# A change to a kernel

A Trainium2 kernel in Tile for eight cores. Each change is traced through the code before it is run; then its result is given, and at the end why.

## The inputs

From the reference program:

~~~python
D_MODEL = 1024
BATCH = 1
SEQ = 256
DEPTH = 2
N_HEADS = 8
HEAD_DIM = 64
QK_WIDTH = 2 * N_HEADS * HEAD_DIM
V_WIDTH = N_HEADS * 2 * HEAD_DIM
Q_BLOCK = 128
ATTN_SCALE = HEAD_DIM ** -0.5
CONV_WIDTH = 31
D_FF = 3584
N_EXPERTS = 8
TOP_K = 2
PLE_DIM = 256
N_EVEN = (DEPTH + 1) // 2
N_ODD = DEPTH // 2
NORM_EPS = 1e-6
LN_EPS = 1e-5
kernel_name = 'hybrid_diffattn_conformer_moe_ple'
~~~

## The kernel

This version passes the check below. Parts that the changes do not touch are left out, as marked.

~~~python
from concourse import mybir
import concourse.bass as bass
from concourse import dve_ops
C8 = ("core_a", "core_b", "hbm")
BF = mybir.dt.bfloat16
HF = mybir.dt.float16
I32 = mybir.dt.int32
U32 = mybir.dt.uint32
F32 = mybir.dt.float32
AF = mybir.ActivationFunctionType
OP = mybir.AluOpType
AX = mybir.AxisListType
GROUPS = [list(range(8))]
def input_shard_spec():
    return {
        "p": (None, None, C8, None),
        "conv_w_dw": (None, None, C8),
        "conv_b_dw": (None, C8),
# ... lines 19 to 26 left out
def kernel(tc, ins, outs):
    nc = tc.nc
    V, A, P, T, S = nc.vector, nc.scalar, nc.gpsimd, nc.tensor, nc.sync
    def dep(inst, on):
        tc.add_manual_dep(
            inst.ins, on.ins.name,
            mybir.DependencyInfo(mybir.DependencyClass.Sync, mybir.DependencyReason.DATA),
            reason="load after send",
# ... lines 35 to 41 stand in the diff
        YB = [ybp.tile([128, 512], F32, name=f"yb{i}") for i in range(4)]
        pid = S.partition_id()
# ... lines 44 to 65 stand in the diff
        S.dma_start(out=wo[:], in_=ins["attn_w_o"][0])
        x0 = sb.tile([128, 256], BF, name="x0")
        for j in range(4):
            S.dma_start(out=x0[32 * j:32 * j + 32, :], in_=ins["x"][0][bass.ds(pid * 32, 32), j * 256:(j + 1) * 256])
        g4_ = wk.tile([128, 2064], BF, name="g4", tag="ydst")
# ... lines 71 to 90 stand in the diff
            if gate_dep[0] is not None:
                dep(i, gate_dep[0])
        NB = 4
        W = []
        for i in range(NB):
            wg_ = sb.tile([128, 8 * 448 + 64], BF, name=f"wg{i}")
            wu_ = sb.tile([128, 8 * 448 + 64], BF, name=f"wu{i}")
            wd_ = sb.tile([128, 4, 1024], BF, name=f"wd{i}")
            P.memset(wg_[:, 3584:3648], 0.0)
            P.memset(wu_[:, 3584:3648], 0.0)
            P.memset(wd_[64:128, 3, :], 0.0)
            W.append((wg_, wu_, wd_))
        def load_ff(w, g, u, d, parts="gud"):
            wg, wu, wd = w
            if "g" in parts:
                load(wg[:, 0:3584].rearrange("p (k f) -> p k f", k=8), g.rearrange("(k p) f -> p k f", p=128))
            if "u" in parts:
                load(wu[:, 0:3584].rearrange("p (k f) -> p k f", k=8), u.rearrange("(k p) f -> p k f", p=128))
# ... lines 109 to 126 stand in the diff
                        pattern=[[-1, 128]], channel_multiplier=1)
        idh = sb.tile([128, 128], HF, name="idh")
        V.tensor_copy(out=idh[:], in_=ident[:])
        idf = sb.tile([128, 128], F32, name="idf")
        V.tensor_copy(out=idf[:], in_=ident[:])
        mask = sb.tile([128, 256], BF, name="mask")
        V.memset(mask[:], 0.0)
        P.affine_select(out=mask[:, 128:256], in_=mask[:, 128:256], compare_op=OP.is_ge, fill=-1e30, base=0,
                        pattern=[[-1, 128]], channel_multiplier=1)
        onesf = sb.tile([1, 128], F32, name="onesf")
        V.memset(onesf[:], 1.0)
        onesb = sb.tile([1, 128], BF, name="onesb")
# ... lines 139 to 144 stand in the diff
            t = sb.tile([n, 128], BF, name=nm)
            P.memset(t[:], 1.0)
            P.affine_select(out=t[:], in_=t[:], compare_op=OP.is_ge, fill=0.0, base=0, pattern=[[1, 128]],
                            channel_multiplier=-w)
            P.affine_select(out=t[:], in_=t[:], compare_op=OP.is_ge, fill=0.0, base=w - 1, pattern=[[-1, 128]],
                            channel_multiplier=w)
            return t
        iota = sb.tile([128, 513], HF, name="iota")
        P.iota(iota[:], pattern=[[1, 513]], base=0, channel_multiplier=0, allow_small_or_imprecise_dtypes=True)
        tri = sb.tile([128, 128], BF, name="tri")
        P.memset(tri[:], 1.0)
        P.affine_select(out=tri[:], in_=tri[:], compare_op=OP.is_gt, fill=0.0, base=0, pattern=[[1, 128]],
                        channel_multiplier=-1)
        ones = sb.tile([128, 128], BF, name="ones")
        P.memset(ones[:], 1.0)
# ... lines 160 to 162 left out
        V.tensor_reduce(out=e32[:], in_=idf[:].rearrange("p (j t) -> p t j", j=4), axis=AX.X, op=OP.add)
        m4 = sb.tile([128, 4, 32], F32, name="m4")
        V.tensor_scalar(out=m4[:], in0=e32[:].unsqueeze(1).to_broadcast([128, 4, 32]), scalar1=1.0 / 1024, scalar2=None, op0=OP.mult)
        e16 = sb.tile([128, 16], F32, name="e16")
        V.tensor_reduce(out=e16[:], in_=idf[:].rearrange("p (r t) -> p t r", r=8), axis=AX.X, op=OP.add)
        m8 = sb.tile([128, 8, 16], F32, name="m8")
        V.tensor_scalar(out=m8[:], in0=e16[:].unsqueeze(1).to_broadcast([128, 8, 16]), scalar1=1.0 / 1024, scalar2=None, op0=OP.mult)
        def sel(val, nm):
            t = sb.tile([128, 2, 32], BF, name=nm)
            V.memset(t[:], 0.0)
            for h in range(2):
                V.tensor_scalar(out=t[:, h, h * 16:(h + 1) * 16], in0=e16[:], scalar1=val, scalar2=None, op0=OP.mult)
            return t
        sel1 = sel(1.0, "sel1")
        selA = sel(16.0, "selA")
        def rsqrt(out, in_):
# ... lines 179 to 198 stand in the diff
            A.activation(out=junk[:], in_=x_all[:, b, :], func=AF.Square, accum_out=ss[:, b:b + 1])
        rs = wk.tile([128, 2], F32, name="rs")
# ... lines 201 to 218 stand in the diff
        A.activation(out=le[:], in_=ls[:], func=AF.Exp)
# ... lines 220 to 270 stand in the diff
            V.scalar_tensor_tensor(out=at[:, 0:n], in0=pe[:, 1, 0:n], scalar=rl[:, 1:2], in1=pe[:, 0, 0:n],
                                   op0=OP.mult, op1=OP.add)
            ap_ = ps([128, 2, 128], HF)
# ... lines 274 to 279 stand in the diff
        T.matmul(oTp[:, 128:256], lhsT=vv[:, 1, :], rhs=aT[:, 1, 128:256], start=False, stop=True)
        oT = sb.tile([128, 256], HF, name="oT")
        V.tensor_scalar(out=oT[:].rearrange("p (h s t) -> p s h t", h=2, s=8),
                        in0=oTp[:].rearrange("p (s h t) -> p s h t", s=8, h=2), scalar1=gs8[:, 0:1], scalar2=None, op0=OP.mult)
        osq = sb.tile([128, 256], BF, name="osq")
        A.activation(out=osq[:].rearrange("p (h s t) -> p s h t", h=2, s=8),
                     in_=oTp[:].rearrange("p (s h t) -> p s h t", s=8, h=2), func=AF.Square)
# ... lines 287 to 296 stand in the diff
                                                     rearrange="R (S t) h d -> S (R t) h d")
                gate_dep[0] = cc.last_trigger
                cc.wait_inc(cc.sems[0], inc, acquire=[dst[:]])
        def allgather(dst, src):
            with tc.collective(replica_groups=GROUPS, shared_outs=[dst[:]], sems=1) as cc:
                inc = cc.remote_dma_broadcast_einops(dst[:], src[:], remote_sem=cc.sems[0],
                                                     repeat="R (h t) d -> S (R t) h d", sizes={"h": 2})
                gate_dep[0] = cc.last_trigger
                cc.wait_inc(cc.sems[0], inc, acquire=[dst[:]])
        def reduce_q(ydst, s):
            xp = ps([128, 256])
            for j in range(4):
                for h in range(2):
                    T.matmul(xp[32 * j:32 * j + 32, :], lhsT=s[:, h, :], rhs=ydst[:, h, j * 256:(j + 1) * 256],
                             start=(h == 0), stop=(h == 1), tile_position=(0, 32 * j))
            return xp
        ysrc = wk.tile([128, 2, 1024], HF, name="ysrc", tag="ysrc")
        for h in range(2):
            for n in range(2):
                yp = ps([128, 512])
                T.matmul(yp[:], lhsT=oT[:, h * 128:(h + 1) * 128], rhs=wo[:, n * 512:(n + 1) * 512], start=True, stop=True)
                if n == 0:
# ... lines 319 to 334 stand in the diff
            T.matmul(gp_[:], lhsT=sel4[:], rhs=g4[:, 2 * i:2 * i + 2, :], start=True, stop=True)
            A.copy(out=gq[:, 2 * i:2 * i + 2, :], in_=gp_[:])
        lnp_ = ps([128, 2, 128])
# ... lines 338 to 343 stand in the diff
        def token_rstd(x):
            j_ = wk.tile([128, 256], BF, name="sqj")
            s1 = wk.tile([128, 1], F32, name="s1")
            A.activation(out=j_[:], in_=x[:], func=AF.Square, accum_out=s1[:])
            mp = ps([128, 1])
            T.matmul(mp[:], lhsT=m4[:].rearrange("p j t -> p (j t)"), rhs=s1[:], start=True, stop=True)
            r1 = wk.tile([128, 1], F32, name="r1")
            V.tensor_scalar(out=r1[:], in0=mp[:], scalar1=1e-6, scalar2=None, op0=OP.add)
            r2 = wk.tile([128, 1], F32, name="r2")
            rsqrt(r2[:], r1[:])
            return r2
        def ple_e(i):
            pp = ps([128, 2, 32], BF)
            for k in range(2):
                T.transpose(pp[:, k, :], p_own[:, i, k * 128:(k + 1) * 128], ident[0:32, 0:32])
            pT = wk.tile([128, 2, 32], BF, name="pT")
            V.tensor_copy(out=pT[:], in_=pp[:])
            ep = ps([128, 256])
            for j in range(4):
                for k in range(2):
                    T.matmul(ep[32 * j:32 * j + 32, :], lhsT=pT[:, k, :], rhs=wproj[:, i, k, j * 256:(j + 1) * 256],
                             start=(k == 0), stop=(k == 1), tile_position=(0, 32 * j))
            e_ = wk.tile([128, 256], F32, name="e_", tag="fa")
            V.tensor_scalar(out=e_[:], in0=ep[:], scalar1=1.0, scalar2=None, op0=OP.mult)
            r = token_rstd(e_)
            eh = sb.tile([128, 256], F32, name=f"eh{i}")
            V.scalar_tensor_tensor(out=eh[:], in0=e_[:], scalar=r[:, 0:1], in1=gq[:, PLE0 + i, :], op0=OP.mult, op1=OP.mult)
            V.tensor_scalar(out=eh[:], in0=eh[:], scalar1=0.5, scalar2=None, op0=OP.mult)
            return eh
        def normq(x, g, dt, r=None):
            r = r or token_rstd(x)
            h = wk.tile([128, 256], dt, name="hq" + str(dt)[-4:])
            V.scalar_tensor_tensor(out=h[:], in0=x[:], scalar=r[:, 0:1], in1=gq[:, g, :], op0=OP.mult, op1=OP.mult)
            return h
        def to_rows(h, dst, idn):
            for n in range(2):
                tp = ps([32, 512])
                for jj in range(2):
                    j = 2 * n + jj
                    T.matmul(tp[:, jj * 256:(jj + 1) * 256], lhsT=idn[:, 32 * j:32 * j + 32], rhs=h[:], start=True, stop=True)
                if n == 0:
                    V.tensor_copy(out=dst[:, 0:512], in_=tp[:])
                else:
                    A.copy(out=dst[:, 512:1024], in_=tp[:])
        def gather_T(src, dt, idn):
            hT = wk2.tile([128, 8, 256], dt, name="hT", tag="xs")
            for k2 in range(4):
                pt = ps([128, 2, 256], dt)
                for kk in range(2):
                    k = k2 * 2 + kk
                    for h in range(2):
                        T.transpose(pt[:, kk, h * 128:(h + 1) * 128], src[:, h, k * 128:(k + 1) * 128], idn[:])
                if k2 % 2 == 0:
                    V.tensor_copy(out=hT[:, k2 * 2:k2 * 2 + 2, :], in_=pt[:])
                else:
                    A.copy(out=hT[:, k2 * 2:k2 * 2 + 2, :], in_=pt[:])
            return hT
        h1s = wk.tile([32, 1024], HF, name="h1s", tag="hs")
        to_rows(normq(x1, FFN0, HF), h1s, idh)
# ... lines 403 to 409 stand in the diff
            wg, wu, wd = w
            act = wk2.tile([128, 4, 256], HF, name="act")
            for c, (f0, fn) in enumerate(FC):
                gp = ps([128, 256])
                up = ps([128, 256])
                for k in range(8):
                    T.matmul(gp[0:fn, :], lhsT=wg[:, k * 448 + f0:k * 448 + f0 + fn], rhs=hT[:, k, :], start=(k == 0), stop=(k == 7))
                for k in range(8):
                    T.matmul(up[0:fn, :], lhsT=wu[:, k * 448 + f0:k * 448 + f0 + fn], rhs=hT[:, k, :], start=(k == 0), stop=(k == 7))
                sl = wk2.tile([128, 256], F32, name="sl")
                A.activation(out=sl[0:fn, :], in_=gp[0:fn, :], func=AF.Silu)
                V.scalar_tensor_tensor(out=act[0:fn, c, :], in0=sl[0:fn, :], scalar=1.0 / 16, in1=up[0:fn, :],
                                       op0=OP.mult, op1=OP.mult)
            yp = YB
# ... lines 424 to 427 left out
                                 rhs=wd[0:fn, c, n * 512:(n + 1) * 512], start=(c == 0), stop=(c == 3))
            return yp
        def reduce_scatter(yp, dt, s):
            ysrc = wk.tile([128, 2, 1024], dt, name="ysrc", tag="ysrc")
            ydst = wk.tile([128, 2, 1024], dt, name="ydst", tag="ydst")
            for h in range(2):
                V.tensor_copy(out=ysrc[:, h, 0:512], in_=yp[h * 2][:])
# ... lines 435 to 442 stand in the diff
        xp = reduce_scatter(yp, HF, selA)
        load_e(1, "gu")
        x2 = wk.tile([128, 256], F32, name="x2", tag="xb")
        V.tensor_tensor(out=x2[:], in0=xp[:], in1=x1[:], op=OP.add)
        def q_matmul(xT, w):
            zp = ps([128, 256])
            for k in range(8):
# ... lines 450 to 453 left out
        def q_T(h, dt, idn):
            tp = ps([128, 2, 128], dt)
            for b in range(2):
                T.transpose(tp[:, b, :], h[:, b * 128:(b + 1) * 128], idn[:])
            xT = wk.tile([128, 4, 2, 32], dt, name="xT" + str(dt)[-4:])
            V.tensor_copy(out=xT[:].rearrange("p j b t -> p b j t"), in_=tp[:].rearrange("p b (j t) -> p b j t", j=4))
            return xT[:].rearrange("p j b t -> p (j b) t")
        def ple(i, x, w, eh, name, tag):
            zp = q_matmul(q_T(normq(x, GATE0 + i, HF), HF, idh), w)
            z = wk.tile([128, 256], F32, name="z", tag="fa")
            A.activation(out=z[:], in_=zp[:], func=AF.Tanh, scale=0.5)
            y = wk.tile([128, 256], F32, name=name, tag=tag)
            V.scalar_tensor_tensor(out=y[:], in0=z[:], scalar=1.0, in1=eh[:], op0=OP.add, op1=OP.mult)
            V.tensor_tensor(out=y[:], in0=y[:], in1=x[:], op=OP.add)
            return y
        x3 = ple(0, x2, gate0, eh0, "x3", "xa")
        h3s = wk.tile([32, 1024], HF, name="h3s", tag="hs")
        to_rows(normq(x3, MIX1, HF), h3s, idh)
        h3a = wk.tile([128, 2, 1024], HF, name="h3a", tag="ydst")
        allgather(h3a, h3s)
        load_e(1, "d")
        load_e(2, "gu")
        h3T = gather_T(h3a, HF, idh)
        dps = ps([128, 32], BF)
# ... lines 478 to 485 stand in the diff
        V.tensor_scalar(out=bgh[:], in0=vt[:, 11:12], scalar1=0.5, scalar2=None, op0=OP.mult)
        unat = sb.tile([128, 30 + 256], HF, name="unat")
        V.memset(unat[:, 0:30], 0.0)
        ap1 = ps([128, 256])
        gp1 = ps([128, 256])
        for j, pp in ((1, gp1), (0, ap1)):
            for k in range(8):
                T.matmul(pp[:], lhsT=pw1[:, k, j * 128:(j + 1) * 128], rhs=h3T[:, k, :], start=(k == 0), stop=(k == 7))
        tg = wk.tile([128, 256], F32, name="tg", tag="fa")
        A.activation(out=tg[:], in_=gp1[:], func=AF.Tanh, scale=0.5, bias=bgh[:, 0:1])
        a1 = wk.tile([128, 256], F32, name="a1", tag="fb")
        V.tensor_scalar(out=a1[:], in0=ap1[:], scalar1=vt[:, 10:11], scalar2=None, op0=OP.add)
        for h in range(2):
            V.scalar_tensor_tensor(
                out=unat[:, 30:286].rearrange("p (s h t) -> p s h t", s=8, h=2)[:, :, h, :],
                in0=tg[:, h * 128:(h + 1) * 128].rearrange("p (s t) -> p s t", s=8), scalar=1.0,
                in1=a1[:, h * 128:(h + 1) * 128].rearrange("p (s t) -> p s t", s=8), op0=OP.add, op1=OP.mult)
        cp = ps([128, 256])
        for k in range(31):
            T.matmul(cp[:], lhsT=diag[:, k, :], rhs=unat[:, k:k + 256], start=(k == 0), stop=(k == 30))
        cT = sb.tile([128, 2, 128], HF, name="cT")
        V.tensor_scalar(out=cT[:].rearrange("p h (s t) -> p s h t", s=8),
                        in0=cp[:].rearrange("p (s h t) -> p s h t", s=8, h=2),
                        scalar1=vt[:, 9:10], scalar2=None, op0=OP.add)
        c_src = sb.tile([128, 2, 128], HF, name="c_src")
        c_dst = sb.tile([128, 2, 128], HF, name="c_dst")
        csp = ps([128, 2, 128], HF)
        for h in range(2):
            T.transpose(csp[:, h, :], cT[:, h, :], idh[:])
# ... lines 515 to 521 stand in the diff
        for h in range(2):
            A.activation(out=cj[:], in_=c_dst[:, h, :], func=AF.Square, accum_out=st[:, 1, h:h + 1])
        lnp = ps([128, 2, 2])
        T.matmul(lnp[:], lhsT=m8[:].rearrange("p r t -> p (r t)"), rhs=st[:], start=True, stop=True)
        ln = sb.tile([128, 4, 2], F32, name="ln")
        V.tensor_copy(out=ln[:, 0, :], in_=lnp[:, 0, :])
        V.scalar_tensor_tensor(out=ln[:, 1, :], in0=ln[:, 0, :], scalar=-1.0, in1=ln[:, 0, :], op0=OP.mult, op1=OP.mult)
        V.scalar_tensor_tensor(out=ln[:, 1, :], in0=lnp[:, 1, :], scalar=1e-5, in1=ln[:, 1, :], op0=OP.add, op1=OP.add)
        rsqrt(ln[:, 2, :], ln[:, 1, :])
        un = wk.tile([128, 2, 128], F32, name="un", tag="fa")
        for h in range(2):
            V.tensor_scalar(out=un[:, h, :], in0=c_dst[:, h, :], scalar1=ln[:, 0, h:h + 1], scalar2=ln[:, 2, h:h + 1],
                            op0=OP.subtract, op1=OP.mult)
        V.tensor_tensor(out=un[:], in0=un[:], in1=lnq[:, 0:1, :].to_broadcast([128, 2, 128]), op=OP.mult)
        V.tensor_tensor(out=un[:], in0=un[:], in1=lnq[:, 1:2, :].to_broadcast([128, 2, 128]), op=OP.add)
        sw = wk.tile([128, 2, 128], HF, name="sw")
        A.activation(out=sw[:], in_=un[:], func=AF.Silu)
        swp = ps([128, 2, 128], HF)
        for h in range(2):
            T.transpose(swp[:, h, :], sw[:, h, :], idh[:])
        swT = wk.tile([128, 8, 2, 16], HF, name="swT")
        V.tensor_copy(out=swT[:].rearrange("p r h t -> p h r t"), in_=swp[:].rearrange("p h (r t) -> p h r t", r=8))
        x3b = wk.tile([128, 256], F32, name="x3b", tag="fb")
        V.tensor_tensor(out=x3b[:], in0=x3[:], in1=gq[:, BPW2, :], op=OP.add)
        x4p = q_matmul(swT[:].rearrange("p r h t -> p r (h t)"), pw2)
        x4 = wk.tile([128, 256], F32, name="x4", tag="xb")
        V.tensor_tensor(out=x4[:], in0=x4p[:], in1=x3b[:], op=OP.add)
        wrf = sb.tile([128, 8, 8], F32, name="wrf")
        A.copy(out=wrf[:], in_=wr[:])
        brp = ps([32, 8])
        T.matmul(brp[:], lhsT=onesb[:, 0:32], rhs=br[:], start=True, stop=True)
        brb = sb.tile([32, 8], F32, name="brb")
        V.tensor_copy(out=brb[:], in_=brp[:])
        h4f = normq(x4, FFN1, F32)
        h4b = wk.tile([128, 256], BF, name="h4b")
        A.copy(out=h4b[:], in_=h4f[:])
# ... lines 558 to 562 left out
        to_rows(h4b, h4s, ident)
        lg = sb.tile([32, 8], F32, name="lg")
        V.tensor_tensor(out=lg[:], in0=rp[:], in1=brb[:], op=OP.add)
        mx = sb.tile([32, 8], F32, name="mx")
        V.max(out=mx[:], in_=lg[:])
        w12 = sb.tile([32, 3], F32, name="w12")
        V.tensor_tensor(out=w12[:, 2:3], in0=mx[:, 0:1], in1=mx[:, 1:2], op=OP.subtract)
        A.activation(out=w12[:, 2:3], in_=w12[:, 2:3], func=AF.Tanh, scale=0.5)
        V.tensor_scalar(out=w12[:, 0:1], in0=w12[:, 2:3], scalar1=0.5, scalar2=0.5, op0=OP.mult, op1=OP.add)
        V.tensor_scalar(out=w12[:, 1:2], in0=w12[:, 2:3], scalar1=-0.5, scalar2=0.5, op0=OP.mult, op1=OP.add)
        ixu = sb.tile([32, 8], U32, name="ixu")
        V.max_index(out=ixu[:], in_max=mx[:], in_values=lg[:])
        ixf = sb.tile([32, 2], F32, name="ixf")
        V.tensor_copy(out=ixf[:], in_=ixu[:, 0:2])
        g1 = sb.tile([32, 8], F32, name="g1")
        V.tensor_scalar(out=g1[:], in0=iota[0:32, 0:8], scalar1=ixf[:, 0:1], scalar2=w12[:, 0:1], op0=OP.is_equal, op1=OP.mult)
        g2 = sb.tile([32, 8], F32, name="g2")
        V.tensor_scalar(out=g2[:], in0=iota[0:32, 0:8], scalar1=ixf[:, 1:2], scalar2=w12[:, 1:2], op0=OP.is_equal, op1=OP.mult)
        V.tensor_tensor(out=h4s[:, 1024:1032], in0=g1[:], in1=g2[:], op=OP.add)
        h4a = wk.tile([128, 2, 1032], BF, name="h4a", tag="ydst")
        allgather(h4a, h4s)
        load_e(3)
        gates = h4a[:, :, 1024:1032]
        m = sb.tile([128, 2, 8], BF, name="m")
        V.tensor_scalar(out=m[:], in0=gates, scalar1=0.0, scalar2=None, op0=OP.is_gt)
        cn8 = ps([8, 1])
        for h in range(2):
            T.matmul(cn8[:], lhsT=m[:, h, :], rhs=ones[:, 0:1], start=(h == 0), stop=(h == 1))
        cntp = ps([128, 8])
        for h in range(2):
            T.matmul(cntp[:], lhsT=ones[:], rhs=m[:, h, :], start=(h == 0), stop=(h == 1))
        posp = ps([128, 2, 8])
# ... lines 595 to 597 left out
        V.tensor_copy(out=cn8s[:], in_=cn8[:])
        cnb = sb.tile([8, 128], BF, name="cnb")
        V.tensor_scalar(out=cnb[:], in0=ones[0:8, :], scalar1=cn8s[:, 0:1], scalar2=None, op0=OP.mult)
# ... lines 601 to 603 left out
        V.tensor_scalar(out=ci[:, 0:8], in0=cntp[0:1, :], scalar1=1.0, scalar2=None, op0=OP.max)
        V.tensor_copy(out=ci[:, 8:16], in_=offp[0:1, :])
        posm = sb.tile([128, 2, 8], F32, name="posm")
        V.scalar_tensor_tensor(out=posm[:], in0=posp[:], scalar=1.0, in1=m[:], op0=OP.add, op1=OP.mult)
        WHY = "column sums of a 256-row 0/1 matrix with at most two ones in a row"
# ... lines 609 to 615 left out
        class Shapes:
            pass
# ... lines 618 to 625 left out
        def shape_regs(e):
            sh = []
            for eng, vals, full in ((T, cT_, False), (V, cV_, True), (A, cA_, True)):
                r = Shapes()
                shapes(eng, r, vals, full, e)
                sh.append(r)
            return sh
        SH = {}
        yT_ = wk.tile([128, 6144], BF, name="yT", tag="early")
        yT = yT_[:].rearrange("p (k s) -> p k s", k=8)
        G = sb.tile([128, 4, 256], BF, name="G")
        def moe_gather(e):
            SH[e] = shape_regs(e)
            rT, rV, rA = SH[e]
            pe_ = wk2.tile([128, 2, 256], BF, name="pe_")
            for h in range(2):
                V.tensor_scalar(out=pe_[:, h, :], in0=iota[:, 1:257], scalar1=posm[:, h, e:e + 1], scalar2=None, op0=OP.is_equal)
            xs = wk2.tile([128, 8, 256], BF, name="xs")
            for k2 in range(4):
                xp_ = ps([128, 2, 256])
                for kk in range(2):
                    k = 2 * k2 + kk
                    for h in range(2):
                        T.matmul(xp_[:, kk, :].shape_from_register(rT.s1), lhsT=h4a[:, h, k * 128:(k + 1) * 128],
                                 rhs=pe_[:, h, :].shape_from_register(rT.s1), start=(h == 0), stop=(h == 1))
                o_, i_ = xs[:, 2 * k2:2 * k2 + 2, :], xp_[:]
                if k2 % 2 == 0:
                    V.tensor_copy(out=o_.shape_from_register(rV.s2), in_=i_.shape_from_register(rV.s2))
                else:
                    A.activation(out=o_.shape_from_register(rA.s2), in_=i_.shape_from_register(rA.s2), func=AF.Copy)
            return xs
        def moe_act(e, xs):
            wg, wu, _ = ew[e]
            rT, rV, rA = SH[e]
            act = wk2.tile([128, 4, 256], BF, name="acte", tag="act")
            for c in range(4):
# ... lines 662 to 666 left out
                sl = wk2.tile([128, 256], F32, name="sl")
                A.activation(out=sl[:].shape_from_register(rA.s1), in_=gu[:, 0, :].shape_from_register(rA.s1), func=AF.Silu)
                V.custom_op(dve_ops.TENSOR_MUL_SAT, out=act[:, c, :].shape_from_register(rV.s1),
                            in0=sl[:].shape_from_register(rV.s1), in1=gu[:, 1, :].shape_from_register(rV.s1),
                            s0=3.3e38, s1=-3.3e38)
            return act
        def moe_down(e, act):
            wd = ew[e][2]
            rT, rV, rA = SH[e]
            for m2 in range(4):
                yp_ = YB[m2][:].rearrange("p (a b) -> p a b", a=2)
# ... lines 678 to 683 left out
                o_ = yT[:, 2 * m2:2 * m2 + 2, bass.ds(r.off, 256)]
# ... lines 685 to 687 left out
                else:
                    A.activation(out=o_, in_=i_, func=AF.Copy)
        def combine_weights():
            sl8 = sb.tile([128, 2, 8], F32, name="sl8")
            V.tensor_tensor(out=sl8[:], in0=offp[:].unsqueeze(1).to_broadcast([128, 2, 8]), in1=m[:], op=OP.mult)
            V.tensor_tensor(out=sl8[:], in0=sl8[:], in1=posm[:], op=OP.add)
            hl = sb.tile([128, 2, 4], F32, name="hl")
            V.tensor_reduce(out=hl[:, :, 0:1], in_=sl8[:], axis=AX.X, op=OP.max)
            V.tensor_reduce(out=hl[:, :, 1:2], in_=sl8[:], axis=AX.X, op=OP.add)
            V.tensor_tensor(out=hl[:, :, 1], in0=hl[:, :, 1], in1=hl[:, :, 0], op=OP.subtract)
            gw = sb.tile([128, 2, 8], F32, name="gw")
            V.tensor_tensor(out=gw[:], in0=sl8[:], in1=hl[:, :, 0:1].to_broadcast([128, 2, 8]), op=OP.is_equal)
            V.tensor_tensor(out=gw[:], in0=gw[:], in1=gates, op=OP.mult)
            V.tensor_reduce(out=hl[:, :, 2:3], in_=gw[:], axis=AX.X, op=OP.add)
            V.tensor_reduce(out=hl[:, :, 3:4], in_=gates, axis=AX.X, op=OP.add)
            V.tensor_tensor(out=hl[:, :, 3], in0=hl[:, :, 3], in1=hl[:, :, 2], op=OP.subtract)
            gt = wk.tile([128, 2, 2, 512], BF, name="gt", tag="ysrc")
            for h in range(2):
                for i in range(2):
                    V.tensor_scalar(out=gt[:, h, i, :], in0=iota[:, 1:513], scalar1=hl[:, h, i:i + 1],
                                    scalar2=hl[:, h, 2 + i:3 + i], op0=OP.is_equal, op1=OP.mult)
            for b2 in range(2):
                gp_ = ps([128, 2, 256])
                for bb in range(2):
                    b = 2 * b2 + bb
                    for h in range(2):
                        for i in range(2):
                            T.matmul(gp_[:, bb, h * 128:(h + 1) * 128], lhsT=gt[:, h, i, b * 128:(b + 1) * 128], rhs=ident[:],
                                     start=(i == 0), stop=(i == 1))
                V.tensor_copy(out=G[:, 2 * b2:2 * b2 + 2, :], in_=gp_[:])
# ... lines 718 to 733 stand in the diff
            for k in range(8):
                T.transpose(tp[:, k * 128:(k + 1) * 128], yT[:, k, b * 128:(b + 1) * 128], ident[:])
            yt = wk2.tile([128, 1024], BF, name="yt", tag="act")
            V.tensor_copy(out=yt[:, 0:512], in_=tp[:, 0:512])
            A.copy(out=yt[:, 512:1024], in_=tp[:, 512:1024])
            for h in range(2):
                for n in range(2):
                    T.matmul(yp[h * 2 + n][:], lhsT=G[:, b, h * 128:(h + 1) * 128], rhs=yt[:, n * 512:(n + 1) * 512],
# ... lines 742 to 744 left out
        V.tensor_tensor(out=x5[:], in0=xp[:], in1=x4[:], op=OP.add)
        x6 = ple(1, x5, gate1, eh1, "x6", "xb")
        x6b = wk.tile([128, 256], BF, name="x6b")
        V.tensor_copy(out=x6b[:], in_=x6[:])
        o6 = wk.tile([32, 1024], BF, name="o6", tag="hs")
        to_rows(x6b, o6, ident)
        o_all = wk.tile([128, 2, 1024], BF, name="o_all", tag="ydst")
        allgather(o_all, o6)
        ov = outs[0][0].rearrange("(r h t) d -> h r t d", r=8, h=2)
        for h in range(2):
            S.dma_start(out=ov[h], in_=o_all[:, h, :])
~~~

## The check

Each version is built for the chip and then run in the instruction-level simulator with its race detector on. The run must end, and the outputs must be finite and agree with the reference within bounds. A version can fail by a data race, a semaphore race, a deadlock, NaN or inf, wrong values, a read of memory that it has not written, or a refusal by the build. The simulator fills memory that was never written with NaN and refuses most reads of bytes that still belong to an earlier tile. Tile gives a tile its slot at its first write; tiles of one tag take their slots in the order in which the code first writes them, while other ready work may be reordered; a deadlock over slots is found when the kernel is built. The race detector takes semaphore waits and drains, with what follows from them, as order. Queue order serves between TensorE's matmuls and transposes, except in the row-tile case below; on another engine it does not order a compute instruction's write after an earlier compute instruction's read, whatever the distance. It also counts as data races, when nothing orders them, two engines on one PSUM bank and 32-partition quadrant, reads included; two matmuls from different row tiles of one tiling mode into one bank and quadrant; and two Pool instructions in which different Q7 cores both read or both write the same 16 partitions, the cores being counted from each operand's start partition. A wait on an engine's compute instruction covers its earlier compute instructions. Most reads of SBUF or PSUM bytes last written under another tensor's name are refused, padding included.

## Change 1, to the kernel above

~~~diff
--- before.py
+++ after.py
@@ -35,7 +35,6 @@
         )
     with tc.sbuf_pool(name="sb", bufs=1) as sb, tc.sbuf_pool(name="wk", bufs=1) as wk, \
             tc.sbuf_pool(name="wk2", bufs=2) as wk2, \
-            tc.sbuf_pool(name="sq", bufs=2) as sqp, \
             tc.psum_pool(name="ps", bufs=4) as psp, tc.psum_pool(name="yb", bufs=1) as ybp:
         def ps(shape, dt=F32):
             return psp.tile(shape, dt, name="ps", tag="ps")
@@ -44,22 +43,24 @@
         early = wk.tile([128, 6144], BF, name="early", tag="early")
         x_all = early[:, 0:2048].rearrange("p (b d) -> p b d", b=2)
         wqkv = early[:, 2048:5120].rearrange("p (k c) -> p k c", k=8)
-        S.dma_start(out=x_all, in_=ins["x"][0].rearrange("(b p) d -> p b d", p=128))
+        xs_ = ins["x"][0].rearrange("(b p) d -> p b d", p=128)
         wq_src = ins["attn_w_qkv"][0].rearrange("(k p) c -> p k c", p=128)
+        vec = sb.tile([16, 128], BF, name="vec")
+        row = sb.tile([1, 6, 128], BF, name="row")
+        A.preload_act_table_set("natural_log_exp_and_others")
+        S.dma_start(out=x_all[:, 0, :], in_=xs_[:, 0, :])
+        V.memset(vec[:], 0.0)
+        A.dma_start(out=vec[0:8, :], in_=ins["mix_norm_g"][0:1, :].rearrange("l (c p) -> (l c) p", p=128))
+        S.dma_start(out=x_all[:, 1, :], in_=xs_[:, 1, :])
         for j in range(3):
             S.dma_start(out=wqkv[:, :, j * 128:(j + 1) * 128],
                         in_=wq_src[:, :, bass.ds(pid * 128 + j * 1024, 128)])
-        vec = sb.tile([16, 128], BF, name="vec")
-        V.memset(vec[:], 0.0)
-        A.dma_start(out=vec[0:8, :], in_=ins["mix_norm_g"][0:1, :].rearrange("l (c p) -> (l c) p", p=128))
-        A.dma_start(out=vec[8:9, :], in_=ins["attn_g_sub"][:, :])
-        A.dma_start(out=vec[9:10, :], in_=ins["conv_b_dw"][:, :])
-        row = sb.tile([1, 2, 128], BF, name="row")
         A.dma_start(out=row[:, 0, :], in_=ins["attn_g_q"][:, :, :].rearrange("o c d -> o (c d)"))
         A.dma_start(out=row[:, 1, :], in_=ins["attn_g_k"][:, :, :].rearrange("o c d -> o (c d)"))
-        lam_in = sb.tile([1, 4, 64], BF, name="lam_in")
         for j, nm in enumerate(("attn_lam_q1", "attn_lam_k1", "attn_lam_q2", "attn_lam_k2")):
-            A.dma_start(out=lam_in[:, j, :], in_=ins[nm][:, :])
+            S.dma_start(out=row[:, 2 + j, 0:64], in_=ins[nm][:, :])
+        S.dma_start(out=vec[8:9, :], in_=ins["attn_g_sub"][:, :])
+        S.dma_start(out=vec[9:10, :], in_=ins["conv_b_dw"][:, :])
         S.dma_start(out=vec[10:12, :],
                     in_=ins["conv_b_pw1"][0].rearrange("(two c) -> two c", two=2)[:, bass.ds(pid * 128, 128)])
         wo = wk.tile([128, 1024], BF, name="wo", tag="hs")
@@ -71,20 +72,16 @@
         g4 = g4_[0:4, 0:2048].rearrange("j (v c) -> j v c", v=8)
         FFN0, FFN1, GATE0, GATE1, PLE0, PLE1, MIX1, BPW2 = range(8)
         for i, nm in ((0, "ffn_norm_g"), (2, "ple_gate_norm_g"), (4, "ple_norm_g")):
-            A.dma_start(out=g4[:, i:i + 2, :], in_=ins[nm][:, :].rearrange("l (j c) -> j l c", j=4))
-        A.dma_start(out=g4[:, 6, :], in_=ins["mix_norm_g"][1].rearrange("(j c) -> j c", j=4))
-        A.dma_start(out=g4[:, 7, :], in_=ins["conv_b_pw2"][0].rearrange("(j c) -> j c", j=4))
+            S.dma_start(out=g4[:, i:i + 2, :], in_=ins[nm][:, :].rearrange("l (j c) -> j l c", j=4))
+        S.dma_start(out=g4[:, 6, :], in_=ins["mix_norm_g"][1].rearrange("(j c) -> j c", j=4))
+        S.dma_start(out=g4[:, 7, :], in_=ins["conv_b_pw2"][0].rearrange("(j c) -> j c", j=4))
         ln8 = sb.tile([8, 2, 128], BF, name="ln8")
-        A.dma_start(out=ln8[:, 0, :], in_=ins["conv_ln_g"][0].rearrange("(r c) -> r c", r=8))
-        A.dma_start(out=ln8[:, 1, :], in_=ins["conv_ln_b"][0].rearrange("(r c) -> r c", r=8))
+        S.dma_start(out=ln8[:, 0, :], in_=ins["conv_ln_g"][0].rearrange("(r c) -> r c", r=8))
+        S.dma_start(out=ln8[:, 1, :], in_=ins["conv_ln_b"][0].rearrange("(r c) -> r c", r=8))
         p_own = sb.tile([32, 2, 256], BF, name="p_own")
-        A.dma_start(out=p_own[:], in_=ins["p"][:, 0].rearrange("l t d -> t l d"))
         dw_in = sb.tile([31, 128], BF, name="dw_in")
-        A.dma_start(out=dw_in[:], in_=ins["conv_w_dw"][0])
         wr = sb.tile([128, 8, 8], BF, name="wr")
-        A.dma_start(out=wr[:], in_=ins["moe_w_router"][0].rearrange("(k p) e -> p k e", p=128))
         br = sb.tile([1, 8], BF, name="br")
-        A.dma_start(out=br[:], in_=ins["moe_b_router"][:, :])
         gate_dep = [None]
         def load(out, in_):
             i = S.dma_start(out=out, in_=in_)
@@ -109,18 +106,25 @@
             if "d" in parts:
                 load(wd[:, 0:3, :], d[0:384, :].rearrange("(c p) n -> p c n", p=128))
                 load(wd[0:64, 3, :], d[384:448, :])
-        def load_sq(src, nm):
-            t = sqp.tile([128, 8, 1024], BF, name=nm, tag="sq")
+        SQ = [sb.tile([128, 8192], BF, name=f"sq{i}") for i in range(2)]
+        wd4 = sb.tile([128, 4, 1024], BF, name="wd4")
+        P.memset(wd4[64:128, 3, :], 0.0)
+        def load_sq(src, t):
+            v = t[:].rearrange("p (k c) -> p k c", k=8)
             sr = src.rearrange("(k p) c -> p k c", p=128)
             for h in range(2):
-                load(t[:, h * 4:h * 4 + 4, :], sr[:, h * 4:h * 4 + 4, :])
-            return t
-        ew = {e: W[(e + 1) % NB] for e in range(8)}
+                load(v[:, h * 4:h * 4 + 4, :], sr[:, h * 4:h * 4 + 4, :])
+            return v
+        ew = dict(zip(range(8), (W[1], W[2], W[3], W[0], (SQ[1][:, 0:3648], SQ[1][:, 3648:7296], wd4), W[1], W[2], W[3])))
         def load_e(e, parts="gud"):
             load_ff(ew[e], ins["moe_w_gate"][0, e], ins["moe_w_up"][0, e], ins["moe_w_down"][0, e], parts)
         ffw = W[0]
         load_ff(ffw, ins["ffn_w_gate"][0], ins["ffn_w_up"][0], ins["ffn_w_down"][0])
-        gate0 = load_sq(ins["ple_w_gate"][0], "gate0")
+        S.dma_start(out=p_own[:], in_=ins["p"][:, 0].rearrange("l t d -> t l d"))
+        S.dma_start(out=dw_in[:], in_=ins["conv_w_dw"][0])
+        S.dma_start(out=wr[:], in_=ins["moe_w_router"][0].rearrange("(k p) e -> p k e", p=128))
+        S.dma_start(out=br[:], in_=ins["moe_b_router"][:, :])
+        gate0 = load_sq(ins["ple_w_gate"][0], SQ[0])
         ident = sb.tile([128, 128], BF, name="ident")
         V.memset(ident[:], 0.0)
         P.affine_select(out=ident[:], in_=ident[:], compare_op=OP.not_equal, fill=1.0, base=0,
@@ -139,6 +143,8 @@
         V.memset(onesb[:], 1.0)
         inv128 = sb.tile([128, 1], BF, name="inv128")
         V.memset(inv128[:], 1.0 / 128)
+        eps6 = sb.tile([128, 1], F32, name="eps6")
+        V.memset(eps6[:], 1e-6)
         mhalf = sb.tile([128, 4], F32, name="mhalf")
         V.memset(mhalf[:], -0.5)
         def blocks(n, w, nm):
@@ -179,20 +185,18 @@
             n, m = in_.shape
             P.tensor_tensor(out=out, in0=in_, in1=mhalf[0:n, 0:m], op=OP.pow)
         vps = ps([128, 16], BF)
-        T.transpose(vps[:], vec[:], ident[0:16, 0:16])
+        T.transpose(vps[:, 0:8], vec[0:8, :], ident[0:8, 0:8])
         vt = sb.tile([128, 16], F32, name="vt")
-        V.tensor_copy(out=vt[:], in_=vps[:])
+        V.tensor_copy(out=vt[:, 0:8], in_=vps[:, 0:8])
         hT = wk2.tile([128, 8, 256], HF, name="hT", tag="xs")
-        for k2 in range(2):
-            pt = ps([128, 4, 256], BF)
-            for kk in range(4):
-                k = k2 * 4 + kk
-                for h in range(2):
-                    T.transpose(pt[:, kk, h * 128:(h + 1) * 128], x_all[:, h, k * 128:(k + 1) * 128], ident[:])
-                if kk % 2 == 0:
-                    V.tensor_scalar(out=hT[:, k, :], in0=pt[:, kk, :], scalar1=vt[:, k:k + 1], scalar2=None, op0=OP.mult)
-                else:
-                    A.activation(out=hT[:, k, :], in_=pt[:, kk, :], func=AF.Copy, scale=vt[:, k:k + 1])
+        for b in range(2):
+            pt = ps([128, 8, 128], BF)
+            for k in range(8):
+                T.transpose(pt[:, k, :], x_all[:, b, k * 128:(k + 1) * 128], ident[:])
+            V.tensor_tensor(out=hT[:, 0:4, b * 128:(b + 1) * 128], in0=pt[:, 0:4, :],
+                            in1=vt[:, 0:4].unsqueeze(2).to_broadcast([128, 4, 128]), op=OP.mult)
+            for k in range(4, 8):
+                A.activation(out=hT[:, k, b * 128:(b + 1) * 128], in_=pt[:, k, :], func=AF.Copy, scale=vt[:, k:k + 1])
         ss = wk.tile([128, 2], F32, name="ss")
         junk = wk.tile([128, 1024], BF, name="junk", tag="ysrc")
         for b in range(2):
@@ -201,18 +205,52 @@
         V.tensor_scalar(out=rs[:], in0=ss[:], scalar1=1.0 / 1024, scalar2=1e-6, op0=OP.mult, op1=OP.add)
         ems = wk.tile([128, 2], F32, name="ems")
         V.tensor_scalar(out=ems[:], in0=rs[:], scalar1=1e-6, scalar2=None, op0=OP.mult)
+        def lnexp(out, in_, **kw):
+            A.activation(out=out, in_=in_, func=AF.Ln, **kw)
+            A.activation(out=out, in_=out, func=AF.Exp, scale=-0.5)
         rs2 = wk.tile([128, 2], F32, name="rs2")
-        rsqrt(rs2[:], rs[:])
+        lnexp(rs2[:], rs[:])
         gq1 = wk.tile([1, 128], F32, name="gq1")
         V.scalar_tensor_tensor(out=gq1[:], in0=row[:, 0, :], scalar=0.125, in1=row[:, 1, :], op0=OP.mult, op1=OP.mult)
         gqp = ps([128, 128])
         T.matmul(gqp[:], lhsT=onesf[:], rhs=gq1[:], start=True, stop=True)
         gqk = sb.tile([128, 128], F32, name="gqk")
         V.tensor_copy(out=gqk[:], in_=gqp[:])
-        gs8 = sb.tile([128, 1], F32, name="gs8")
-        V.tensor_scalar(out=gs8[:], in0=vt[:, 8:9], scalar1=0.8, scalar2=None, op0=OP.mult)
+        qkT = sb.tile([128, 2, 256], HF, name="qkT")
+        vv = sb.tile([128, 2, 128], HF, name="vv")
+        qps = []
+        for b in range(2):
+            qp = ps([128, 384])
+            for k in range(8):
+                T.matmul(qp[:], lhsT=hT[:, k, b * 128:(b + 1) * 128], rhs=wqkv[:, k, :], start=(k == 0), stop=(k == 7))
+            qps.append(qp)
+        r4s, qns = [], []
+        for b in range(2):
+            sq = wk2.tile([128, 256], F32, name="sqqk", tag="sl")
+            A.activation(out=sq[:], in_=qps[b][:, 0:256], func=AF.Square)
+            s4 = wk2.tile([128, 4], F32, name="s4")
+            V.tensor_reduce(out=s4[:], in_=sq[:].rearrange("p (c d) -> p c d", c=4), axis=AX.X, op=OP.add)
+            r4 = wk2.tile([128, 4], F32, name="r4")
+            lnexp(r4[:], s4[:], scale=1.0 / 64, bias=ems[:, b:b + 1])
+            r4s.append(r4)
+        for b in range(2):
+            qp, r4 = qps[b], r4s[b]
+            qn = wk2.tile([128, 4, 64], HF, name="qn")
+            for c in range(2):
+                V.scalar_tensor_tensor(out=qn[:, c, :], in0=qp[:, c * 64:(c + 1) * 64], scalar=r4[:, c:c + 1],
+                                       in1=gqk[:, c * 64:(c + 1) * 64], op0=OP.mult, op1=OP.mult)
+            V.tensor_tensor(out=qn[:, 2:4, :], in0=qp[:, 128:256].rearrange("p (c d) -> p c d", c=2),
+                            in1=r4[:, 2:4].unsqueeze(2).to_broadcast([128, 2, 64]), op=OP.mult)
+            A.activation(out=vv[:, b, :], in_=qp[:, 256:384], func=AF.Copy, scale=rs2[:, b:b + 1])
+            tp = ps([128, 2, 128], HF)
+            for j in range(2):
+                T.transpose(tp[:, j, :], qn[:, 2 * j:2 * j + 2, :].rearrange("p c d -> p (c d)"), idh[:])
+            if b == 0:
+                V.tensor_copy(out=qkT[:, :, b * 128:(b + 1) * 128], in_=tp[:])
+            else:
+                A.copy(out=qkT[:, :, b * 128:(b + 1) * 128], in_=tp[:])
         lp = wk.tile([1, 2, 64], F32, name="lp")
-        V.tensor_tensor(out=lp[:], in0=lam_in[:, 0::2, :], in1=lam_in[:, 1::2, :], op=OP.mult)
+        V.tensor_tensor(out=lp[:], in0=row[:, 2:6:2, 0:64], in1=row[:, 3:6:2, 0:64], op=OP.mult)
         ls = wk.tile([1, 2], F32, name="ls")
         V.tensor_reduce(out=ls[:], in_=lp[:], axis=AX.X, op=OP.add)
         le = wk.tile([1, 2], F32, name="le")
@@ -220,51 +258,36 @@
         nl = wk.tile([1, 1], F32, name="nl")
         V.tensor_tensor(out=nl[:], in0=le[:, 1:2], in1=le[:, 0:1], op=OP.subtract)
         V.tensor_scalar(out=nl[:], in0=nl[:], scalar1=-0.2, scalar2=None, op0=OP.add)
+        aT = sb.tile([128, 2, 256], HF, name="aT")
+        sps, rls, pes = [], [], []
+        for b in range(2):
+            n = 128 * (b + 1)
+            sp = ps([128, 2, 256])
+            for c in range(2):
+                T.matmul(sp[:, c, 0:n], lhsT=qkT[c * 64:(c + 1) * 64, 0, b * 128:(b + 1) * 128],
+                         rhs=qkT[c * 64:(c + 1) * 64, 1, 0:n], start=True, stop=False)
+                T.matmul(sp[:, c, 0:n], lhsT=ident[:], rhs=mask[:, 256 - n:256], start=False, stop=True)
+            sps.append(sp)
+        nlam = sb.tile([128, 1], F32, name="nlam")
         lam_ps = ps([128, 1])
         T.matmul(lam_ps[:], lhsT=onesf[:], rhs=nl[:], start=True, stop=True)
-        nlam = sb.tile([128, 1], F32, name="nlam")
         V.tensor_copy(out=nlam[:], in_=lam_ps[:])
-        qkT = sb.tile([128, 2, 256], HF, name="qkT")
-        vv = sb.tile([128, 2, 128], HF, name="vv")
-        for b in range(2):
-            qp = ps([128, 384])
-            for k in range(8):
-                T.matmul(qp[:], lhsT=hT[:, k, b * 128:(b + 1) * 128], rhs=wqkv[:, k, :], start=(k == 0), stop=(k == 7))
-            sq = wk.tile([128, 256], F32, name="sqqk", tag="fa")
-            A.activation(out=sq[:], in_=qp[:, 0:256], func=AF.Square)
-            A.activation(out=vv[:, b, :], in_=qp[:, 256:384], func=AF.Copy, scale=rs2[:, b:b + 1])
-            s4 = wk.tile([128, 4], F32, name="s4")
-            V.tensor_reduce(out=s4[:], in_=sq[:].rearrange("p (c d) -> p c d", c=4), axis=AX.X, op=OP.add)
-            V.tensor_scalar(out=s4[:], in0=s4[:], scalar1=1.0 / 64, scalar2=ems[:, b:b + 1], op0=OP.mult, op1=OP.add)
-            r4 = wk.tile([128, 4], F32, name="r4")
-            rsqrt(r4[:], s4[:])
-            qn = wk2.tile([128, 4, 64], HF, name="qn")
-            for c in range(2):
-                V.scalar_tensor_tensor(out=qn[:, c, :], in0=qp[:, c * 64:(c + 1) * 64], scalar=r4[:, c:c + 1],
-                                       in1=gqk[:, c * 64:(c + 1) * 64], op0=OP.mult, op1=OP.mult)
-            V.tensor_tensor(out=qn[:, 2:4, :], in0=qp[:, 128:256].rearrange("p (c d) -> p c d", c=2),
-                            in1=r4[:, 2:4].unsqueeze(2).to_broadcast([128, 2, 64]), op=OP.mult)
-            tp = ps([128, 2, 128], HF)
-            for j in range(2):
-                T.transpose(tp[:, j, :], qn[:, 2 * j:2 * j + 2, :].rearrange("p c d -> p (c d)"), idh[:])
-            A.copy(out=qkT[:, :, b * 128:(b + 1) * 128], in_=tp[:])
-        aT = sb.tile([128, 2, 256], HF, name="aT")
         for b in range(2):
             n = 128 * (b + 1)
-            sp = [ps([128, 256]), ps([128, 256])]
-            for c in range(2):
-                T.matmul(sp[c][:, 0:n], lhsT=qkT[c * 64:(c + 1) * 64, 0, b * 128:(b + 1) * 128],
-                         rhs=qkT[c * 64:(c + 1) * 64, 1, 0:n], start=True, stop=False)
-                T.matmul(sp[c][:, 0:n], lhsT=ident[:], rhs=mask[:, 256 - n:256], start=False, stop=True)
             nm = wk2.tile([128, 2], F32, name="nm")
             l2 = wk2.tile([128, 2], F32, name="l2")
             pe = wk2.tile([128, 2, 256], F32, name="pe", tag="act")
+            V.tensor_reduce(out=nm[:], in_=sps[b][:, :, 0:n], axis=AX.X, op=OP.max, negate=True)
             for c in range(2):
-                V.tensor_reduce(out=nm[:, c:c + 1], in_=sp[c][:, 0:n], axis=AX.X, op=OP.max, negate=True)
-                A.activation(out=pe[:, c, 0:n], in_=sp[c][:, 0:n], func=AF.Exp, bias=nm[:, c:c + 1],
+                A.activation(out=pe[:, c, 0:n], in_=sps[b][:, c, 0:n], func=AF.Exp, bias=nm[:, c:c + 1],
                              accum_out=l2[:, c:c + 1])
+            rls.append(l2)
+            pes.append(pe)
+        for b in range(2):
+            n = 128 * (b + 1)
+            pe = pes[b]
             rl = wk2.tile([128, 2], F32, name="rl")
-            V.reciprocal(out=rl[:], in_=l2[:])
+            V.reciprocal(out=rl[:], in_=rls[b][:])
             V.tensor_tensor(out=rl[:, 1:2], in0=rl[:, 1:2], in1=nlam[:], op=OP.mult)
             V.tensor_scalar(out=pe[:, 0, 0:n], in0=pe[:, 0, 0:n], scalar1=rl[:, 0:1], scalar2=None, op0=OP.mult)
             at = wk2.tile([128, 256], HF, name="at")
@@ -274,6 +297,11 @@
             for kb in range(b + 1):
                 T.transpose(ap_[:, kb, :], at[:, kb * 128:(kb + 1) * 128], idh[:])
             A.copy(out=aT[:, 0:b + 1, b * 128:(b + 1) * 128], in_=ap_[:, 0:b + 1, :])
+        vp2 = ps([128, 16], BF)
+        T.transpose(vp2[:], vec[:], ident[0:16, 0:16])
+        V.tensor_copy(out=vt[:, 8:16], in_=vp2[:, 8:16])
+        gs8 = sb.tile([128, 1], F32, name="gs8")
+        V.tensor_scalar(out=gs8[:], in0=vt[:, 8:9], scalar1=0.8, scalar2=None, op0=OP.mult)
         oTp = ps([128, 256])
         T.matmul(oTp[:, 0:128], lhsT=vv[:, 0, :], rhs=aT[:, 0, 0:128], start=True, stop=True)
         T.matmul(oTp[:, 128:256], lhsT=vv[:, 0, :], rhs=aT[:, 0, 128:256], start=True, stop=False)
@@ -287,10 +315,8 @@
         osp = ps([128, 2])
         for h in range(2):
             T.matmul(osp[:, h:h + 1], lhsT=osq[:, h * 128:(h + 1) * 128], rhs=inv128[:], start=True, stop=True)
-        os_ = wk.tile([128, 2], F32, name="os")
-        V.tensor_scalar(out=os_[:], in0=osp[:], scalar1=1e-6, scalar2=None, op0=OP.add)
         ro = wk.tile([128, 2], F32, name="ro")
-        rsqrt(ro[:], os_[:])
+        lnexp(ro[:], osp[:], bias=eps6[:, 0:1])
         def alltoall(dst, src):
             with tc.collective(replica_groups=GROUPS, shared_outs=[dst[:]], sems=1) as cc:
                 inc = cc.remote_dma_broadcast_einops(dst[:], src[:], remote_sem=cc.sems[0],
@@ -319,16 +345,7 @@
                     V.tensor_scalar(out=ysrc[:, h, 0:512], in0=yp[:], scalar1=ro[:, h:h + 1], scalar2=None, op0=OP.mult)
                 else:
                     A.activation(out=ysrc[:, h, 512:1024], in_=yp[:], func=AF.Copy, scale=ro[:, h:h + 1])
-        ydst = wk.tile([128, 2, 1024], HF, name="ydst", tag="ydst")
-        alltoall(ydst, ysrc)
-        wproj_ = wk.tile([128, 6144], BF, name="wproj", tag="early")
-        wproj = wproj_[:, 0:4096].rearrange("p (i k c) -> p i k c", i=2, k=2)
-        for i in range(2):
-            load(wproj[:, i], ins["ple_w_proj"][i].rearrange("(k p) c -> p k c", p=128))
-        pw1 = sb.tile([128, 8, 256], BF, name="pw1")
-        pw1_src = ins["conv_w_pw1"][0].rearrange("(k p) c -> p k c", p=128)
-        for j in range(2):
-            load(pw1[:, :, j * 128:(j + 1) * 128], pw1_src[:, :, bass.ds(pid * 128 + j * 1024, 128)])
+        A.preload_act_table_set("silu_and_others")
         gq = sb.tile([128, 8, 256], BF, name="gq")
         for i in range(4):
             gp_ = ps([128, 2, 256])
@@ -338,6 +355,12 @@
         T.matmul(lnp_[:], lhsT=sel8[:], rhs=ln8[:], start=True, stop=True)
         lnq = sb.tile([128, 2, 128], BF, name="lnq")
         A.copy(out=lnq[:], in_=lnp_[:])
+        ydst = wk.tile([128, 2, 1024], HF, name="ydst", tag="ydst")
+        alltoall(ydst, ysrc)
+        wproj_ = wk.tile([128, 6144], BF, name="wproj", tag="early")
+        wproj = wproj_[:, 0:4096].rearrange("p (i k c) -> p i k c", i=2, k=2)
+        for i in range(2):
+            load(wproj[:, i], ins["ple_w_proj"][i].rearrange("(k p) c -> p k c", p=128))
         xp = reduce_q(ydst, sel1)
         x1 = wk.tile([128, 256], F32, name="x1", tag="xa")
         V.tensor_tensor(out=x1[:], in0=xp[:], in1=x0[:], op=OP.add)
@@ -403,7 +426,15 @@
         h1a = wk.tile([128, 2, 1024], HF, name="h1a", tag="ydst")
         allgather(h1a, h1s)
         h1T = gather_T(h1a, HF, idh)
-        pw2 = load_sq(ins["conv_w_pw2"][0], "pw2")
+        eh0 = ple_e(0)
+        eh1 = ple_e(1)
+        diag_ = wk.tile([128, 6144], BF, name="diag", tag="early")
+        diag = diag_[:, 0:31 * 128].rearrange("p (k c) -> p k c", k=31)
+        pw1 = diag_[:, 4096:6144].rearrange("p (k c) -> p k c", k=8)
+        pw1_src = ins["conv_w_pw1"][0].rearrange("(k p) c -> p k c", p=128)
+        for j in range(2):
+            load(pw1[:, :, j * 128:(j + 1) * 128], pw1_src[:, :, bass.ds(pid * 128 + j * 1024, 128)])
+        pw2 = load_sq(ins["conv_w_pw2"][0], SQ[1])
         load_e(0)
         FC = ((0, 128), (128, 128), (256, 128), (384, 64))
         def ffn(w, hT):
@@ -435,8 +466,6 @@
                 A.copy(out=ysrc[:, h, 512:1024], in_=yp[h * 2 + 1][:])
             alltoall(ydst, ysrc)
             return reduce_q(ydst, s)
-        eh0 = ple_e(0)
-        eh1 = ple_e(1)
         eh0 = ple_e(0)
         eh1 = ple_e(1)
         yp = ffn(ffw, h1T)
@@ -478,8 +507,8 @@
         T.transpose(dps[:, 0:31], dw_in[:], ident[0:31, 0:31])
         dwT = sb.tile([128, 31], F32, name="dwT")
         V.tensor_scalar(out=dwT[:], in0=dps[:, 0:31], scalar1=0.5, scalar2=None, op0=OP.mult)
-        diag_ = wk.tile([128, 6144], BF, name="diag", tag="early")
-        diag = diag_[:, 0:31 * 128].rearrange("p (k c) -> p k c", k=31)
+        eh0 = ple_e(0)
+        eh1 = ple_e(1)
         for k in range(31):
             P.tensor_scalar(out=diag[:, k, :], in0=ident[:], scalar1=dwT[:, k:k + 1], scalar2=None, op0=OP.mult)
         bgh = sb.tile([128, 1], F32, name="bgh")
@@ -515,7 +544,7 @@
         V.tensor_copy(out=c_src[:], in_=csp[:])
         alltoall(c_dst, c_src)
         load_e(2, "d")
-        gate1 = load_sq(ins["ple_w_gate"][1], "gate1")
+        gate1 = load_sq(ins["ple_w_gate"][1], SQ[0])
         st = wk.tile([128, 2, 2], F32, name="st")
         V.tensor_reduce(out=st[:, 0, :], in_=c_dst[:], axis=AX.X, op=OP.add)
         cj = wk.tile([128, 128], BF, name="cj")
@@ -718,16 +747,14 @@
         xs = moe_gather(0)
         acts = None
         for e in range(8):
-            if e >= NB - 1 and e + 0 < 8:
-                pass
             act = moe_act(e, xs)
             if e == 0:
                 combine_weights()
             if e < 7:
                 xs = moe_gather(e + 1)
             moe_down(e, act)
-            if 0 <= e + NB < 8:
-                load_e(e + NB)
+            if e < 3:
+                load_e(e + 5)
         yp = YB
         for b in range(4):
             tp = ps([128, 1024], BF)
~~~

### Trace

1. Hunks in order.
 - Pools: `sq` pool goes.
 - Head loads: `x_all` is loaded in halves; `vec` and `row` move up; `row` becomes [1,6,128] and absorbs `lam_in`; an act table is preloaded.
 - `g4`, `ln8`, `p_own`, `dw_in`, `wr`, `br` loads go to the S queue.
 - `load_sq` writes fixed tiles `SQ[0]`, `SQ[1]` in `sb`; new `wd4`; `ew` becomes an explicit table with expert 4 in `SQ[1]` and `wd4`.
 - `eps6` is new. `vec` is transposed in two parts; `hT` is built by token block; `lnexp` replaces several `rsqrt` calls.
 - Attention is split into phases, with `sp` as [128,2,256].
 - The first `alltoall` follows `gq`/`lnq`; `pw1` moves into the tag `early` beside `diag`.
 - `ple_e` pairs now stand at three places.
 - `gate1` goes to `SQ[0]`.
 - The MoE loop loads `e + 5` for `e < 3`.

2. Head loads. `row[:, 2 + j, 0:64]` for j = 0..3 writes rows 2, 3, 4, 5. The reads `row[:, 2:6:2, 0:64]` take 2 and 4, and `row[:, 3:6:2, 0:64]` take 3 and 5, so q1·k1 and q2·k2 pair as before. The unwritten columns 64:128 of those rows are not read. `vec` is memset whole before any row lands. The first transpose reads rows 0:8; `vp2` reads all 16 and supplies `vt[:, 8:16]` before `gs8`. Closed by `V.tensor_copy(out=vt[:, 8:16], in_=vp2[:, 8:16])`.

3. Is `hT` complete? For b = 0 and 1, V fills k 0:4 and A fills k = 4..7, each in 128 columns. `pt` is 8·128·2 = 2048 bytes, one bank. The V instruction takes one tensor from PSUM and one from SBUF, which the Trainium skill's page on PSUM permits. V and A both touch the bank, and the dependency tracking keeps two engines on one bank in order.

4. `lnexp`: exp(−0.5·ln(v)) is v^−0.5. `rs` already holds mean + 1e-6; `r4` uses `scale=1.0 / 64, bias=ems`, the old sum; `ro` uses `bias=eps6`, which is memset to 1e-6. The arguments are positive. Values agree.

5. PSUM in attention. `sp` is 2·256·4 = 2048 bytes, one bank. Does the second `start=True` destroy the first group? For c = 0 the QK matmul starts and the mask matmul stops; only then does c = 1 start in the same bank. The clear affects bits, not data, and group 0 takes no more additions. Closed by loop order. Live slots: two `qps` and one `tp`, later two `sps` and `lam_ps`, within `bufs=4`.

6. `early` has one slot. Its order is `early`, `wproj`, `diag`, `yT`. `pw1 = diag_[:, 4096:6144]` is loaded after the first `ple_e` pair, yet two later pairs read `wproj`. Can a cycle form? The `pw1` DMA waits for the release of `wproj`, hence for the third pair, after `dwT`. The third pair needs `ps` slots after `dps`, and so needs `h3T`, x3, `ffn(ffw, ...)` and `gate0`. Those weights were queued on S before the `pw1` load. Nothing on that path reads `pw1`, `pw2` or expert weights; `ap1` and `gp1` follow the third pair. Even a fully ordered S queue leaves no cycle. The `diag` region ends at column 3968, below 4096.

7. Space, as the growth is `wd4` 8192 − `pw1` 4096 + `row` 1024 − `lam_in` 512 + 64 = 4672 bytes. Per partition: four W sets 4·22784 = 91136, SQ 32768, `wd4` 8192; the other printed `sb` tiles about 26560, together 158656. `wk`: `early` 12288, `ydst` 4128, `ysrc` 4096, `hs` 2080, four x/f tags 4096, the rest about 7424, together 34112. `wk2`: 2·9376 = 18752. Total 211520 against about 212,800 (about 208 KiB). It fits by about 1,300 bytes as far as printed lines show.

8. `SQ` reuse. `SQ[0]` holds `gate0`, last read in x3, and then `gate1`, loaded after `c_dst`. `SQ[1]` holds `pw2`, read in x4. The same tensor names persist, so dependencies order the overwrites.

9. Expert table by hand: 0→W[1], 1→W[2], 2→W[3], 3→W[0], 4→(`SQ[1][:, 0:3648]`, `SQ[1][:, 3648:7296]`, `wd4`), 5→W[1], 6→W[2], 7→W[3]. Who loads each? `load_e(0)` before the ffn; `load_e(1, "gu")` and `load_e(1, "d")`; `load_e(2, "gu")` and `load_e(2, "d")`; `load_e(3)` after the h4 allgather. In the loop, e = 0 gives 5, e = 1 gives 6, e = 2 gives 7, and e = 3..7 give none. The old loop, `if 0 <= e + NB < 8: load_e(e + NB)`, gave 4, 5, 6, 7.

10. Is there any `load_e(4)`? None is printed and no diff line adds one. The unprinted lines are unchanged, and in the old version expert 4 was already supplied by the loop at e = 0. The printed lines therefore show no load for expert 4.

11. Consequence at e = 4. `moe_act(4, xs)` takes gate and up weights from `SQ[1]`, whose bytes are the finite `pw2` matrix: wrong numbers, but written ones. `moe_down(4, act)` takes `wd = ew[e][2]`, that is `wd4`. Its only write is `P.memset(wd4[64:128, 3, :], 0.0)`. Chunks 0, 1, 2 on all 128 partitions, and chunk 3 on partitions 0:64, have no writer. The matmul instructions themselves are left out, but `wd` is the down operand. The reading is of never-written memory, filled with NaN. The memset gives the tile its slot, so the build has no missing allocation to report.

12. Pad columns, briefly: the expert 4 pads 3584:3648 lie in written `SQ[1]` bytes, finite, and meet the zero rows of `wd4`. They add no fault of their own.

13. Weighing. The slot order of `early` and the space close. The missing expert 4 load is certain on every schedule. It causes wrong gate and up values first, which stay silent, then the read of unwritten `wd4` in `moe_down(4, ...)`, well before any output comparison. If that read were not flagged as such, NaN would still fail the version. The forecast is a refusal for reading memory that was never written.

Verdict before the run: it reads memory that it has not written, or goes out of bounds (chance of passing: 3 in 100).

### Result

The version failed with a data race.

~~~text
concourse.bass_interp.WorkerRaceCondition: Worker process crashed during simulation: 1 (exit code 1), 2 (exit code 1), 3 (exit code 1), 4 (exit code 1), 5 (exit code 1), 6 (exit code 1), 7 (exit code 1), 8 (exit code 1)
Worker 1 raised bass_rust.PsumBankConflict: PSUM bank conflict (core 0): PE WRITE(ps_360) and the earlier PE WRITE(ps_360) both use PSUM bank 0, partitions 0-31, and nothing orders them: the earlier instruction is PE instruction #75 and engine PE is only synchronized with PE instructions through #71. PSUM collision: two Tensor Engine matmuls from different row tiles (stationary operands at SBUF partitions 0 and 64, tiling mode 64x128) write the same PSUM bank quadrant (partitions 0-127 and 0-127) without ordering. The PE array runs different row tiles of one tiling mode concurrently; on trn2 t [cut]
Prior Instruction I-361 :  PE Matmult out=[dt.float32@ps_360_set:[[512, 128], [1, 128]]] in=[dt.float16@qkT_298_set+256:[[512, 64], [1, 128]], dt.float16@qkT_298_set:[[512, 64], [1, 128]]] start_tensor_calc=True stop_tensor_calc=False tile_size=(64, 128) tile_position=(0, 0) ldweights=False  layer=timed_kernel
Current Instruction I-363 :  PE Matmult out=[dt.float32@ps_360_set+256:[[512, 128], [1, 128]]] in=[dt.float16@qkT_298_set+33024:[[512, 64], [1, 128]], dt.float16@qkT_298_set+32768:[[512, 64], [1, 128]]] start_tensor_calc=True stop_tensor_calc=False tile_size=(64, 128) tile_position=(64, 0) ldweights=False  layer=timed_kernel
Prior Instruction Traceback:
File "kernel.py", line 267, in kernel
T.matmul(sp[:, c, 0:n], lhsT=qkT[c * 64:(c + 1) * 64, 0, b * 128:(b + 1) * 128],
Current Instruction Traceback:
File "kernel.py", line 267, in 
~~~

## Trying a fix

The message names PE #75 (I-361) and the later I-363 writing `ps_360` in bank 0. Both are the QK matmul: c = 0 takes partitions 0:64, tile (0, 0), and c = 1 takes 64:128, tile (64, 0). `sp = ps([128, 2, 256])` put both in one 2048-byte bank; separate tiles parted them before. PE is synchronized only through #71, and queue order does not serve across row tiles. The repair tried here gives each row tile its own bank. Indexing the two banks by c, with b inside, keeps two `ps` slots; four tiles plus `lam_ps` would want five. Of the QK matmuls, bank c then sees only row tile c. No other printed site splits rows. Steps 9 to 11 also hold: expert 4 has no load, so `load_e(4)` is added after `pw2`'s last read.

~~~diff
--- before.py
+++ after.py
@@ -260,13 +260,11 @@
         V.tensor_scalar(out=nl[:], in0=nl[:], scalar1=-0.2, scalar2=None, op0=OP.add)
         aT = sb.tile([128, 2, 256], HF, name="aT")
-        sps, rls, pes = [], [], []
+        sps, rls, pes = [ps([128, 2, 256]), ps([128, 2, 256])], [], []
         for b in range(2):
             n = 128 * (b + 1)
-            sp = ps([128, 2, 256])
             for c in range(2):
-                T.matmul(sp[:, c, 0:n], lhsT=qkT[c * 64:(c + 1) * 64, 0, b * 128:(b + 1) * 128],
+                T.matmul(sps[c][:, b, 0:n], lhsT=qkT[c * 64:(c + 1) * 64, 0, b * 128:(b + 1) * 128],
                          rhs=qkT[c * 64:(c + 1) * 64, 1, 0:n], start=True, stop=False)
-                T.matmul(sp[:, c, 0:n], lhsT=ident[:], rhs=mask[:, 256 - n:256], start=False, stop=True)
-            sps.append(sp)
+                T.matmul(sps[c][:, b, 0:n], lhsT=ident[:], rhs=mask[:, 256 - n:256], start=False, stop=True)
         nlam = sb.tile([128, 1], F32, name="nlam")
         lam_ps = ps([128, 1])
@@ -278,7 +276,7 @@
             l2 = wk2.tile([128, 2], F32, name="l2")
             pe = wk2.tile([128, 2, 256], F32, name="pe", tag="act")
-            V.tensor_reduce(out=nm[:], in_=sps[b][:, :, 0:n], axis=AX.X, op=OP.max, negate=True)
             for c in range(2):
-                A.activation(out=pe[:, c, 0:n], in_=sps[b][:, c, 0:n], func=AF.Exp, bias=nm[:, c:c + 1],
+                V.tensor_reduce(out=nm[:, c:c + 1], in_=sps[c][:, b, 0:n], axis=AX.X, op=OP.max, negate=True)
+                A.activation(out=pe[:, c, 0:n], in_=sps[c][:, b, 0:n], func=AF.Exp, bias=nm[:, c:c + 1],
                              accum_out=l2[:, c:c + 1])
             rls.append(l2)
@@ -612,4 +610,5 @@
         allgather(h4a, h4s)
         load_e(3)
+        load_e(4)
         gates = h4a[:, :, 1024:1032]
         m = sb.tile([128, 2, 8], BF, name="m")
~~~

Each score bank now receives row tile c and full-height mask matmuls only. The b = 0 group stops before the b = 1 group starts in its bank, so the cleared bits harm nothing. The `ps` count and the space stay as they were. `load_e(4)` fills `SQ[1]` after `x4` read `pw2`, and fills `wd4` except its zero rows. The remaining risk is a fault further on, in the reuse of `early` or in a left-out line. A pass is likelier than not. Chance of passing: 77 in 100.

The patched version passed the check.

The run confirms that the two edits together pass; it was not run on a chip, and no run tested `load_e(4)` alone. The message as printed numbers only the earlier matmul, PE #75; the later one is given as I-363. The patch cures the fault by giving each row tile its own bank. It gives up the single reduction over both c, and the b = 0 reads of a bank now wait for the b = 1 matmuls there. The four `YB` banks, not used until the ffn, were another place for the scores.

## Why change 1 failed

The check's text states the rule: TensorE queue order serves, except across row tiles, and two row tiles of one tiling mode may not write one bank and quadrant unordered. The Trainium skill's PSUM page agrees. Before the change, `sp = [ps([128, 256]), ps([128, 256])]` gave each c its own bank. A chip may be exposed too: that page measured error 1004 for such writes at 4 or more fp32 columns, and here there are at least 128. Whether the full-array mask matmul in between would separate them on silicon is not run.

The second rule is that each expert in `ew` needs its own weights loaded into its tiles before they are used for it. The old loop loaded expert 4 at e = 0; `load_e(e + 5)` starts at 5.

The trace in hindsight. Step 5 went wrong. It asked only about accumulation bits, "Does the second `start=True` destroy the first group?", and closed on loop order. It never asked which row tile each matmul uses, though the `lhsT` slice `qkT[c * 64:(c + 1) * 64, 0, ...]` shows it and the check's text states the exception.

Steps 9 to 11 hold on the printed lines. The first run stopped before expert 4, and the patched version adds `load_e(4)`, so the outcome without that load is not run. Step 13 ranked that fault first because step 5 had closed the earlier one.

Step 12 says the pads of expert 4, columns 3584:3648, lie in written `SQ[1]` bytes. In `SQ[1]` itself those are the gate slice's columns; the up slice's pad is 7232:7296, also inside the loaded 8192 columns. Step 7's space total rests partly on tiles not itemised there.

To carry over. When a change merges PSUM tiles into one bank, list the stationary operand's start partition and height for every matmul that writes it; matmuls from different row tiles of one tiling mode need separate banks, separate 32-partition quadrants, or an order beyond the TensorE queue.
